# A change to a kernel

A Trainium2 kernel in Tile for eight cores. Each change is traced through the code before it is run; then its result is given, and at the end why.

## The inputs

From the reference program:

~~~python
D_MODEL = 1024
BATCH = 1
SEQ = 512
DEPTH = 2
CHUNK = 64
N_BRANCH = 4
BRANCH_WIDTH = D_MODEL // N_BRANCH
RET_HEADS = 4
RET_DV = BRANCH_WIDTH // RET_HEADS
RET_DK = RET_DV // 2
ATT_HEADS = 4
ATT_DH = BRANCH_WIDTH // ATT_HEADS
ATT_LEFT_CHUNKS = 8
ATT_MAX_REL = 128
GLA_HEADS = 4
GLA_DV = BRANCH_WIDTH // GLA_HEADS
GLA_DK = GLA_DV // 2
GLA_GATE_RANK = 16
GLA_GATE_TAU = 16.0
S5_GROUP = 16
S5_GROUPS = BRANCH_WIDTH // S5_GROUP
S5_STATE = 64
D_FF = ((8 * D_MODEL // 3 + 255) // 256) * 256
DEEPNORM_ALPHA = (2.0 * DEPTH) ** 0.25
DEEPNORM_BETA = (8.0 * DEPTH) ** -0.25
LN_EPS = 1e-5
IN_SIZES = (
    RET_HEADS * RET_DK, RET_HEADS * RET_DK, RET_HEADS * RET_DV, RET_HEADS * RET_DV,
    ATT_HEADS * ATT_DH, ATT_HEADS * ATT_DH, ATT_HEADS * ATT_DH,
    GLA_HEADS * GLA_DK, GLA_HEADS * GLA_DK, GLA_HEADS * GLA_DV, GLA_HEADS * GLA_DV,
    GLA_GATE_RANK,
    BRANCH_WIDTH,
)
IN_WIDTH = sum(IN_SIZES)
~~~

The reference program's inputs, by name, type and shape, before any split over the cores:

~~~text
x: bfloat16 [1, 512, 1024]
w_in: bfloat16 [2, 1024, 2576]
gla_w_a: bfloat16 [2, 16, 128]
gla_b_a: bfloat16 [2, 128]
att_rel_bias: bfloat16 [2, 4, 257]
s5_lambda_re: bfloat16 [2, 16, 64]
s5_lambda_im: bfloat16 [2, 16, 64]
s5_log_dt: bfloat16 [2, 16]
s5_b_re: bfloat16 [2, 16, 64, 16]
s5_b_im: bfloat16 [2, 16, 64, 16]
s5_c_re: bfloat16 [2, 16, 16, 64]
s5_c_im: bfloat16 [2, 16, 16, 64]
s5_d: bfloat16 [2, 256]
s5_w_glu: bfloat16 [2, 256, 256]
s5_b_glu: bfloat16 [2, 256]
w_gate: bfloat16 [2, 4, 1024, 1024]
b_gate: bfloat16 [2, 4, 1024]
w_branch: bfloat16 [2, 4, 256, 1024]
w_out: bfloat16 [2, 1024, 1024]
ln1_g: bfloat16 [2, 1024]
ln1_b: bfloat16 [2, 1024]
w_ffn_gate: bfloat16 [2, 1024, 2816]
w_ffn_up: bfloat16 [2, 1024, 2816]
w_ffn_down: bfloat16 [2, 2816, 1024]
ln2_g: bfloat16 [2, 1024]
ln2_b: bfloat16 [2, 1024]
~~~

## The kernel

This version passes the check below. Parts that the changes do not touch are left out, as marked.

~~~python
import contextlib
import math
import numpy as np
import ml_dtypes
from concourse import mybir
import concourse.bass as bass
BF = mybir.dt.bfloat16
F32 = mybir.dt.float32
ACT = mybir.ActivationFunctionType
OP = mybir.AluOpType
AX = mybir.AxisListType
G8 = [list(range(8))]
ALPHA = (2.0 * 2) ** 0.25
EPS = 1e-5
# ... lines 15 to 34 left out
def _consts():
# ... lines 36 to 38 left out
    ones = np.full((128, 128), 1.0 / 1024)
    dd = (p[:, None] % 32 == p[None, :] % 32) * 1.0
    a2 = 2 * ALPHA
    ahi = float(np.float32(a2).astype(ml_dtypes.bfloat16))
    alo = a2 - ahi
# ... lines 44 to 69 left out
    mk = np.zeros((2, 128, 1))
    mk[0, 0:64] = -1e30
    return _bf(cb), cf, rk.astype(np.float32), rq.astype(np.float32), dm.astype(np.float32), mk.astype(np.float32)
def kernel(tc, ins, outs):
    nc = tc.nc
    V, S, P, T, SP = nc.vector, nc.scalar, nc.gpsimd, nc.tensor, nc.sync
# ... lines 76 to 78 left out
    uu = pid % 2
# ... lines 80 to 86 left out
    pad_d = nc.dram_tensor("rbpad", [2, 512], BF)
    ET = mybir.EngineType
    with contextlib.ExitStack() as st:
# ... lines 90 to 92 left out
        xp = st.enter_context(tc.sbuf_pool(name="xs", bufs=2))
        pp = st.enter_context(tc.psum_pool(name="ps", bufs=8))
        def bank(dt=F32):
            return pp.tile([128, 512 if dt == F32 else 1024], dt, tag="bank", name="bank")
        def act(name, shape, dt=BF, tag=None):
            return ap_.tile(shape, dt, tag=tag or name, name=name)
# ... lines 99 to 104 left out
        def dma(o, i):
            return SP.dma_start(out=o, in_=i)
        def dmg(o, i):
            return P.dma_start(out=o, in_=i)
        def mm(o, lhsT, rhs, start, stop):
            return T.matmul(o, lhsT, rhs, start=start, stop=stop)
        cur = {}
        def warm(n):
            if n:
                b = bank()
                for _ in range(n):
                    mm(b[:], idle[:, 0:128], idle[:], True, True)
        def cc(o, i, **kw):
            c = cur["c"]
            sem = c.sems[cur["n"]]
            cur["n"] += 1
            inc = c.remote_dma_broadcast_einops(o, i, remote_sem=sem, **kw)
            c.wait_inc(sem, inc, acquire=[o])
# ... lines 123 to 130 left out
        ident, jrev, ones = cb[:, 0:128], cb[:, 128:256], cb[:, 256:384]
        dd, ahi, alo = cb[64:128, 384:448], cb[:, 448:576], cb[:, 576:704]
# ... lines 133 to 143 left out
        aqTs = [cst("aqT%d" % l, [66, 256]) for l in range(2)]
# ... lines 145 to 153 left out
        Hs = [cst("H%d" % l, [128, 2, 64]) for l in range(2)]
        for l in range(2):
            src = pad_d[l, :]
# ... lines 157 to 164 left out
        def load_win(l, w, part):
# ... lines 166 to 168 left out
            if part == 0:
                A, C = wt("wA", [128, 8, 128]), wt("wC", [128, 8, 128])
# ... lines 171 to 175 left out
            else:
                D, N = wt("wD", [128, 8, 32]), wt("wN", [128, 8, 256])
# ... lines 178 to 188 left out
        def swap_win(w):
            for d in (w["A"], w["C"]):
                V.tensor_copy(d[:, :, 96:112], d[:, :, 80:96])
                V.tensor_copy(d[:, :, 112:128], d[:, :, 64:80])
        def load_gates(l, w):
            wg = w1("wgate", [128, 4, 8, 128])
            for b in range(4):
                dma(wg[:, b], ins["w_gate"][l, b].rearrange("(k p) c -> p k c", p=128))
            w["wg"] = wg
        def load_mix(l, w):
            war, wgl, ws5 = wt("war", [128, 4, 128]), wt("wgl", [64, 4, 128]), wt("ws5", [128, 2, 128])
            br = ins["w_branch"][l]
            gluP = wt("gluP", [128, 2, 2, 128])
# ... lines 202 to 210 left out
            w.update(war=war, wgl=wgl, ws5=ws5, glu=glu, gluP=gluP)
        def glu_perm(w):
            for q in range(2):
                S.copy(w["gluP"][:, q].rearrange("p m (r i) -> p m r i", i=16), w["glu"][:, q].rearrange("p (r m i) -> p m r i", m=2, i=16))
        def load_out(l, w):
            wo = w1("wout", [128, 8, 1024])
            for k in range(2):
                dma(wo[:, 4 * k:4 * k + 4], ins["w_out"][l, 512 * k:512 * k + 512].rearrange("(k p) c -> p k c", p=128))
            w["wo"] = wo
        def load_ffn(l, w):
            fg, fu, fd = w1("wfg", [128, 8, 352]), w1("wfu", [128, 8, 352]), w1("wfd", [128, 3, 1024])
            for k in range(2):
                dma(fg[:, 4 * k:4 * k + 4], ins["w_ffn_gate"][l, 512 * k:512 * k + 512].rearrange("(k p) c -> p k c", p=128))
                dma(fu[:, 4 * k:4 * k + 4], ins["w_ffn_up"][l, 512 * k:512 * k + 512].rearrange("(k p) c -> p k c", p=128))
            dma(fd[:, 0:2], ins["w_ffn_down"][l, 0:256].rearrange("(k p) c -> p k c", p=128))
            dma(fd[0:96, 2], ins["w_ffn_down"][l, 256:352])
            w.update(fg=fg, fu=fu, fd=fd)
        W = [{}, {}]
        load_win(0, W[0], 0)
        rkT, rqT = cst("rkT", [128, 512], F32), cst("rqT", [128, 256], F32)
        dma(rkT[64:128], rk_d[:, :])
        dma(rqT[64:128], rq_d[bass.ds(uu, 1)].rearrange("a p f -> (a p) f"))
        cf = cst("cf", [128, 271], F32)
        dma(cf[:], cf_d[:, :])
        um, em, kt, gm, gmn = cf[:, 0:128], cf[:, 128:130], cf[:, 130:267], cf[:, 267:269], cf[:, 269:271]
        load_win(0, W[0], 1)
        mk = cst("mk", [128, 1], F32)
        dma(mk[:], mk_d[bass.ds(uu, 1)].rearrange("a p o -> (a p) o"))
        dmT = cst("dmT", [128, 640], F32)
        dma(dmT[:], dm_d[bass.ds(pid, 1)].rearrange("a p f -> (a p) f"))
        load_gates(0, W[0])
        load_mix(0, W[0])
        load_out(0, W[0])
        load_ffn(0, W[0])
        load_win(1, W[1], 0)
        load_win(1, W[1], 1)
        load_mix(1, W[1])
        akT = cst("akT", [66, 512])
        V.memset(akT[64:66, :], 1.0)
        avA = cst("avA", [128, 4, 65])
# ... lines 251 to 268 stand in the diff
        rowsS, rowsM = cst("rowsS", [128, 8], F32), cst("rowsM", [128, 76], F32)
        csT = cst("csT", [128, 2, 2, 16], F32)
        bias_h = cst("biash", [128, 12], F32)
        def rows_s5():
            b = bank(BF)
            T.transpose(b[:, 0:8], rS[:], ident[0:8, 0:8])
            for l in range(2):
                for i in range(2):
                    T.transpose(b[:, 16 + 32 * l + 16 * i:32 + 32 * l + 16 * i], cS[:, l, i, :], ident[0:16, 0:16])
            V.tensor_copy(rowsS[:], b[:, 0:8])
            V.tensor_copy(csT[:].rearrange("p l a i -> p (l a i)"), b[:, 16:80])
        def rows_misc():
            b = bank(BF)
            T.transpose(b[:, 0:76], rM[:], ident[0:76, 0:76])
            V.tensor_copy(rowsM[:], b[:, 0:76])
            V.tensor_scalar(bias_h[:], rowsM[:, 64:76], 0.5, None, OP.mult)
        def prep_gla(l, w):
            bt = bank(BF)
            for k in range(8):
                T.transpose(bt[0:16, 128 * k:128 * k + 128], w["ga"][:, k, :], ident)
            gT = act("gaT", [16, 1024], tag="stt")
            S.copy(gT[:], bt[0:16, :])
            w["gT"] = gT
        def prep_gla2(l, w):
            gT = w["gT"]
            b = bank()
            for k in range(8):
                mm(b[:, 32 * k:32 * k + 32], gT[:, 128 * k:128 * k + 128], wa[:, l, :], True, True)
            V.tensor_copy(w["N"][:, :, 160:192], b[:, 0:256].rearrange("p (k c) -> p k c", c=32))
        def prep_s5(l, w):
# ... lines 299 to 307 left out
            def frac(dst, src):
# ... lines 309 to 355 left out
            bb = act("s5bb", [128, 2, 16], F32)
# ... lines 357 to 361 left out
            def cpow(vr, vi, lo, n, tag):
                re, im = act(tag + "re", [128, n, 16], F32), act(tag + "im", [128, n, 16], F32)
                x1, x2 = act(tag + "x1", [128, n, 16], F32), act(tag + "x2", [128, n, 16], F32)
                sh = [128, n, 16]
                ar = aR[:, lo:lo + n].unsqueeze(2).to_broadcast(sh)
                ai = aI[:, lo:lo + n].unsqueeze(2).to_broadcast(sh)
                br, bi = vr.unsqueeze(1).to_broadcast(sh), vi.unsqueeze(1).to_broadcast(sh)
# ... lines 369 to 378 left out
            re, im = cpow(bb[:, 0], bb[:, 1], 5, 4, "s5u")
            pre = act("s5pre", [128, 2, 4, 2, 16])
            b0 = act("s5b0", [128, 2, 4, 2, 16])
            masked(pre[:, 0], re[:], gm, 4)
            masked(pre[:, 1], im[:], gm, 4)
            for ri in range(2):
                masked(b0[:, ri], bb[:, ri].unsqueeze(1).to_broadcast([128, 4, 16]), gm, 4)
# ... lines 386 to 391 left out
            w.update(pre=pre, b0=b0, MRf=MR, MIf=MI, MR=fl(MR[:, 1:5]), MI=fl(MI[:, 1:5]), MN=fl(MN[:, 1:5]))
        def prep_s5_pe(l, w):
            fl = lambda a: a.rearrange("p j g i -> p (j g i)")
            b = bank(BF)
            SI = wt("s5SI", [128, 2, 128])
            for ri in range(2):
                T.transpose(b[:, 128 * ri:128 * ri + 128], w["pre"][:, ri].rearrange("p j g i -> p (j g i)"), ident)
            V.tensor_copy(SI[:].rearrange("p a c -> p (a c)"), b[:, 0:256])
            b = bank()
            mm(b[:, 0:128], fl(w["b0"][:, 0]), fl(w["MRf"][:, 0:4]), True, False)
            mm(b[:, 0:128], fl(w["b0"][:, 1]), fl(w["MIf"][:, 0:4]), False, True)
            TP = wt("s5TP", [128, 128])
            V.tensor_scalar(TP[:], ident, w["dcol"], None, OP.mult)
            for j in range(4):
                sl = TP[32 * j:32 * j + 32, 32 * j:128]
                V.tensor_tensor(sl, sl, b[32 * j:32 * j + 32, 0:128 - 32 * j], OP.add)
            w.update(SI=SI, TP=TP)
        I32 = mybir.dt.int32
        def rsqrt(v, tag, n):
            y, q = act(tag + "y", [128, n], F32), act(tag + "q", [128, n], F32)
            V.tensor_scalar(y[:].bitcast(I32), v.bitcast(I32), -0.5, 1597463007.0, OP.mult, OP.add)
            V.tensor_tensor(q[:], y[:], y[:], OP.mult)
            V.tensor_tensor(q[:], q[:], v, OP.mult)
# ... lines 415 to 454 stand in the diff
            for a in range(2):
                V.bn_stats(st6[:, a], o[:, a])
                V.bn_aggr(mv[:, a], st6[:, a])
            V.tensor_scalar(rr[:], mv[:, :, 1], EPS, None, OP.add)
            rr = rsqrt(rr[:], "hnr", 2)
            for a in range(2):
                V.tensor_scalar(t[:, a], o[:, a], mv[:, a, 0:1], rr[:, a:a + 1], OP.subtract, OP.mult)
            V.scalar_tensor_tensor(dst, t[:], 0.1875, sg, OP.mult, OP.mult)
        def col_of(i, j):
# ... lines 464 to 517 stand in the diff
            S.activation(az[:], az[:], ACT.Exp, scale=-1.0)
            S.activation(az[:], az[:], ACT.Ln, bias=1.0)
            V.scalar_tensor_tensor(la[:], zb[:], 0.0, az[:], OP.min, OP.subtract)
            pd = bank()
            mm(pd[64:128, 0:256], dd, q64[64:128], True, True)
            qd = act("qd", [128, 256])
            S.copy(qd[64:128], pd[64:128, 0:256])
            V.memset(aqT[64:65, :], 0.0)
            mb = act("mb", [128, 2])
            for a in range(2):
                b = bank()
                for j in (2 * a, 2 * a + 1):
                    r = slice(64 * (j % 2), 64 * (j % 2) + 64)
                    q = aqT[:, 64 * j:64 * j + 64]
                    if j >= 2:
                        mm(b[r, 0:128 * (j - 1)], q[0:66], akT[0:66, 0:128 * (j - 1)], True, True)
                    for i in range(max(0, j - 1), 2 * a + 2):
                        s = min(i, j)
                        mm(b[r, 128 * i:128 * i + 128], q[0:64], akT[0:64, 128 * s:128 * s + 128], True, False)
                        mm(b[r, 128 * i:128 * i + 128], H[:, j - s, :], jrev, False, True)
# ... lines 538 to 540 left out
            for i in range(4):
                o = (rX if i < 2 else rY)[:, [0, 256, 0, 128][i]:][:, 0:64 * (4 - i)]
                mm(o, k64[64:128, 128 * i:128 * i + 128], qd[64:128, 64 * i:256], True, True)
            V.tensor_tensor(PR[:, 0:448], rX[:, 0:448], dmT[:, 0:448], OP.mult)
            V.tensor_tensor(PR[:, 448:640], rY[:, 0:192], dmT[:, 448:640], OP.mult)
            if l == 0:
                prep_s5_pe(0, w)
            pV = bank()
            for i, ri in enumerate((0, 1, 1, 0)):
                mm(pV[:, 128 * i:128 * i + 128], w["SI"][:, ri], u4[:], True, True)
            P1, P2 = act("s5P1", [128, 256], F32), act("s5P2", [128, 256], F32)
            V.tensor_tensor(P1[:], pV[:, 0:256], flat(w["T1"][:]), OP.mult)
            V.tensor_tensor(P2[:], pV[:, 256:512], flat(w["T2"][:]), OP.mult)
            V.tensor_tensor(P1[:], P1[:], P2[:], OP.add)
            V.tensor_tensor_scan(Wt[:, 1:257], flat(w["r4"][:]), P1[:], 0.0, OP.mult, OP.add)
            Q1, Q2 = act("s5Q1", [128, 256]), act("s5Q2", [128, 256])
            V.tensor_tensor(Q1[:], Wt[:, 0:256], flat(w["U1"][:]), OP.mult)
            V.tensor_tensor(Q2[:], Wt[:, 0:256], flat(w["U2"][:]), OP.mult)
# ... lines 559 to 565 stand in the diff
            V.scalar_tensor_tensor(sg[:].rearrange("p a b e -> p (a b e)"), th[:], 1.0, pG[:, 0:256], OP.add, OP.mult)
            b = bank()
            for a in range(2):
                mm(b[64:65, 128 * a:128 * a + 128], mb[:, a:a + 1], ident, True, True)
            V.tensor_copy(aqT[64:65, :], b[64:65, 0:256])
            oar = act("oar", [128, 2, 128])
            ro = bank()
            for j in range(4):
                o = ro[64 * (j % 2):64 * (j % 2) + 64, 64 * (j // 2):64 * (j // 2) + 64]
# ... lines 575 to 588 stand in the diff
                o = (aX if i < 2 else aY)[:, [0, 256, 0, 128][i]:][:, 0:64 * (4 - i)]
                n = min(128, 64 * (4 - i))
                ks = akT[:, 128 * i:128 * i + 128]
                mm(o[:, 0:n], ks[0:65], aqT[0:65, 64 * i:64 * i + n], True, False)
                mm(o[:, 0:n], jrev, H[:].rearrange("p d t -> p (d t)")[:, 0:n], False, True)
                if i < 2:
                    mm(o[:, 128:], ks[0:66], aqT[0:66, 64 * (i + 2):256], True, True)
# ... lines 596 to 603 stand in the diff
            mm(b[:, 0:128], um, la[:].rearrange("p i d -> p (i d)"), True, True)
            kd, kdb = act("kd", [128, 4, 32], F32), act("kdb", [128, 4, 32])
            S.activation(kd[:].rearrange("p i d -> p (i d)"), b[:, 0:128], ACT.Exp)
            V.tensor_tensor(kdb[:], kd[:], gkz[:, :, 0:32], OP.mult)
# ... lines 608 to 614 left out
            mm(y, w["TP"][:], u4[:], True, False)
# ... lines 616 to 620 left out
            S.activation(y2[:], y, ACT.Square)
            S.mul(yq[:], y, 0.25)
            V.tensor_scalar(y2[:], y2[:], 0.044715, 1.0, OP.mult, OP.add)
            V.tensor_tensor(y3[:], y2[:], y, OP.mult)
            S.activation(y3[:], y3[:], ACT.Tanh, scale=math.sqrt(2 / math.pi))
            ys = act("ys", [128, 128])
            V.scalar_tensor_tensor(ys[:], y3[:], 1.0, yq[:], OP.add, OP.mult)
            s5r = bufs["s5r"]
            cc(s5r[:], ys[:], repeat="R (a i) n -> S (R i) a n", sizes={"i": 16})
            ao = bank()
            for j in range(4):
                o = ao[64 * (j % 2):64 * (j % 2) + 64, 65 * (j // 2):65 * (j // 2) + 65]
                for i in range(j + 1):
                    mm(o, PT[:, col_of(i, j):col_of(i, j) + 64], avA[:, i], i == 0, i == j)
            av = ao[:, 0:130].rearrange("p (a e) -> p a e", e=65)
            rc = act("rc", [128, 2], F32)
            V.reciprocal(rc[:], av[:, :, 64])
            for a in range(2):
# ... lines 639 to 646 stand in the diff
                V.scalar_tensor_tensor(stt[:, n], stt[:, n - 1], gn[:, n:n + 1], bu[n % 2][0:32, 64 * (n // 2):64 * (n // 2) + 64], OP.mult, OP.add)
            sto = act("sto", [32, 4, 64])
# ... lines 649 to 655 stand in the diff
            sndA = act("sndA", [128, 256])
# ... lines 657 to 828 stand in the diff
~~~

## The check

Each version is built for the chip and then run in the instruction-level simulator with its race detector on. The run must end, and the outputs must be finite and agree with the reference within bounds. A version can fail by a data race, a semaphore race, a deadlock, NaN or inf, wrong values, a read of memory that it has not written, or a refusal by the build. The simulator fills memory that was never written with NaN and refuses most reads of bytes that still belong to an earlier tile. Tile gives a tile its slot at its first write; tiles of one tag take their slots in the order in which the code first writes them, while other ready work may be reordered; a deadlock over slots is found when the kernel is built.

## Change 1, to the kernel above

~~~diff
--- before.py
+++ after.py
@@ -251,18 +251,21 @@
         V.memset(avA[:, :, 64:65], 1.0)
         Wt = cst("Wt", [128, 257], F32)
         V.memset(Wt[:, 0:1], 0.0)
-        def xtiles():
-            return [xp.tile([128, 8, 4, 64], BF, name="xT%d" % h, tag="xT%d" % h) for h in range(2)]
-        xT = xtiles()
+        def xtiles(name, **kw):
+            return [xp.tile([128, 8, 8, 32], BF, name="%s%d" % (name, h), tag="%s%d" % (name, h), **kw) for h in range(2)]
+        xT = xtiles("xT")
         warm(8)
         for i in range(4):
             b = bank(BF)
             for c in range(8):
                 T.transpose(b[:, 128 * c:128 * c + 128], xin[i // 2][:, i % 2, 128 * c:128 * c + 128], ident)
-            for h in range(2):
-                (V.tensor_copy if h == i % 2 else S.copy)(xT[h][:, 2 * i:2 * i + 2].rearrange("p r c t -> p c r t"), b[:, 512 * h:512 * h + 512].rearrange("p (c r t) -> p c r t", c=4, t=64))
+            for z in range(2):
+                r = 4 * (i % 2)
+                (V.tensor_copy if z == i % 2 else S.copy)(
+                    xT[i // 2][:, r:r + 4, 4 * z:4 * z + 4].rearrange("p r c t -> p c r t"),
+                    b[:, 512 * z:512 * z + 512].rearrange("p (c r t) -> p c r t", c=4, t=32))
         def own_chunk():
-            xo = [xp.tile([128, 4, 64], BF, name="xown%d" % h, tag="xown%d" % h) for h in range(2)]
+            xo = [xp.tile([128, 8, 32], BF, name="xown%d" % h, tag="xown%d" % h) for h in range(2)]
             for h in range(2):
                 V.tensor_copy(xo[h][:].unsqueeze(1), xT[h][:, bass.ds(pid, 1), :, :])
             return [t[:] for t in xo]
@@ -415,40 +418,33 @@
             V.scalar_tensor_tensor(q[:], q[:], -10.0 / 3, q[:], OP.add, OP.mult)
             V.scalar_tensor_tensor(y[:], q[:], 5.0, y[:], OP.add, OP.mult)
             return y
-        def layer_norm(ps, g, bt, send, nwarm):
+        def ln_evac(ps, tag):
+            sh = [128, 8, 32]
+            xb, sq = act("lnx" + tag, sh), act("lnq" + tag, sh)
+            f = ps[:, 0:256].rearrange("p (c t) -> p c t", t=32)
+            S.copy(xb[:], f)
+            S.activation(sq[:], f, ACT.Square)
+            return f, xb, sq
+        def ln_rest(ev, g, bt, tag, xname):
+            f, xb, sq = ev
+            sh = [128, 8, 32]
             bm, be = bank(), bank()
-            for h in range(2):
-                xb, sq = act("lnx%d" % h, [128, 4, 64]), act("lnq%d" % h, [128, 4, 64])
-                f = ps[h][:, 0:256].rearrange("p (c t) -> p c t", t=64)
-                if h == 0:
-                    S.copy(xb[:], f)
-                    S.activation(sq[:], f, ACT.Square)
-                else:
-                    V.tensor_copy(xb[:], f)
-                    V.tensor_tensor(sq[:], xb[:], xb[:], OP.mult)
-                for c in range(4):
-                    mm(bm[:, 0:64], ones, xb[:, c], h == 0 and c == 0, h == 1 and c == 3)
-                for c in range(4):
-                    mm(be[:, 0:64], ones, sq[:, c], h == 0 and c == 0, h == 1 and c == 3)
-            warm(nwarm)
-            m2, vr = act("lnm2", [128, 64], F32), act("lnvr", [128, 64], F32)
-            mu = act("lnmu", [128, 64], F32)
-            V.tensor_copy(mu[:], bm[:, 0:64])
+            for c in range(8):
+                mm(bm[:, 0:32], ones, xb[:, c], c == 0, c == 7)
+            for c in range(8):
+                mm(be[:, 0:32], ones, sq[:, c], c == 0, c == 7)
+            m2, vr, mu = act("lnm2" + tag, [128, 32], F32), act("lnvr" + tag, [128, 32], F32), act("lnmu" + tag, [128, 32], F32)
+            y = act("lny" + tag, sh, F32, tag="s5P1" if tag == "0" else "s5P2")
+            V.tensor_copy(mu[:], bm[:, 0:32])
             S.activation(m2[:], mu[:], ACT.Square)
-            sh = [128, 4, 64]
-            y = [act("lny%d" % h, sh, F32, tag="s5P%d" % (h + 1)) for h in range(2)]
-            sub = lambda h: V.tensor_tensor(y[h][:], ps[h][:, 0:256].rearrange("p (c t) -> p c t", t=64), mu[:].unsqueeze(1).to_broadcast(sh), OP.subtract)
-            sub(0)
-            V.scalar_tensor_tensor(vr[:], be[:, 0:64], 4 * EPS, m2[:], OP.add, OP.subtract)
-            sub(1)
-            ry = rsqrt(vr[:], "lnr", 64)
-            for h in range(2):
-                V.scalar_tensor_tensor(y[h][:], y[h][:], 0.375, ry[:].unsqueeze(1).to_broadcast(sh), OP.mult, OP.mult)
-                x = xp.tile([128, 4, 64], BF, name="xown%d" % h, tag="xown%d" % h)
-                for c in range(4):
-                    k = 4 * h + c
-                    V.tensor_scalar(x[:, c], y[h][:, c], g[:, k:k + 1], bt[:, k:k + 1], OP.mult, OP.add)
-                send(h, x)
+            V.tensor_tensor(y[:], f, mu[:].unsqueeze(1).to_broadcast(sh), OP.subtract)
+            V.scalar_tensor_tensor(vr[:], be[:, 0:32], 4 * EPS, m2[:], OP.add, OP.subtract)
+            V.tensor_tensor(y[:], y[:], g.unsqueeze(2).to_broadcast(sh), OP.mult)
+            ry = rsqrt(vr[:], "lnr" + tag, 32)
+            V.scalar_tensor_tensor(y[:], y[:], 0.375, ry[:].unsqueeze(1).to_broadcast(sh), OP.mult, OP.mult)
+            x = xp.tile(sh, BF, name=xname, tag=xname)
+            V.tensor_tensor(x[:], y[:], bt.unsqueeze(2).to_broadcast(sh), OP.add)
+            return x
         def head_norm(o, sg, dst):
             st6, mv, rr = act("hn6", [128, 2, 6], F32), act("hnmv", [128, 2, 2], F32), act("hnr", [128, 2], F32)
             t = act("hnt", [128, 2, 64], F32)
@@ -464,54 +460,67 @@
             return [0, 256, 448, 576][i] + 64 * (j - i)
         def flat(a):
             return a.rearrange("p a n -> p (a n)")
-        def layer(l, w, xT, xown, bufs):
+        def layer_state(l, w, xT):
+            return dict(l=l, w=w, xT=xT, pA=bank(), pC=bank(), pB=bank(), xo=[],
+                        rv=act("rv", [128, 4, 64]), gv=act("gv", [128, 4, 64]), gkz=act("gkz", [128, 4, 64], F32),
+                        gt=act("gt", [128, 4, 512]))
+        def proj(z, h):
+            w, x = z["w"], z["xT"][h]
+            xo = act("xo%d" % h, [128, 8, 2, 64])
+            xv = x[:].rearrange("p (a b) c t -> p b a c t", b=2)
+            for b in range(2):
+                V.tensor_copy(xo[:, :, :, 32 * b:32 * b + 32].rearrange("p c j t -> p j c t"), xv[:, b, bass.ds(uu, 2, 2)])
+            z["xo"].append(xo)
+            for c in range(8):
+                mm(z["pA"][:, 256 * h:256 * h + 256], w["A"][:, c], x[:, :, c, :], c == 0, c == 7)
+            for c in range(8):
+                mm(z["pC"][:, 128 * h:128 * h + 128], w["C"][:, c], xo[:, c].rearrange("p j t -> p (j t)"), c == 0, c == 7)
+        def proj_s5(z, h):
+            w, x = z["w"], z["xT"][h]
+            for c in range(8):
+                xq = x[:, :, c, :].rearrange("p r (n j) -> p r n j", j=4)
+                for j in range(4):
+                    mm(z["pB"][32 * j:32 * j + 32, 64 * h:64 * h + 64], w["B"][:, c], xq[:, :, :, j], c == 0, c == 7)
+        def proj_nat(z, i):
+            w, x = z["w"], z["xT"][i // 2]
+            b = bank()
+            for c in range(8):
+                for r in range(4):
+                    mm(b[32 * r:32 * r + 32, 0:256], x[:, 4 * (i % 2) + r, c, :], w["N"][:, c], c == 0, c == 7)
+            S.copy(z["gkz"][:, i], b[:, 128:192])
+            S.copy(z["gv"][:, i], b[:, 192:256])
+            S.copy(z["rv"][:, i], b[:, 0:64])
+            S.copy(avA[:, i, 0:64], b[:, 64:128])
+        def mix_gate(z, br, h):
+            l = z["l"]
+            b = bank()
+            for c in range(8):
+                mm(b[:, 0:256], z["w"]["wg"][:, br, c], z["xT"][h][:, :, c, :], c == 0, c == 7)
+            tg = act("gtmp%d" % (br % 2), [128, 256], F32)
+            S.activation(tg[:], b[:, 0:256], ACT.Tanh, bias=bias_h[:, 4 * l + br:4 * l + br + 1], scale=0.5)
+            S.activation(z["gt"][:, br, 256 * h:256 * h + 256], tg[:], ACT.Identity, bias=1.0)
+        def proj_evac(z):
+            l, w = z["l"], z["w"]
+            pA, pC, aqT = z["pA"], z["pC"], aqTs[l]
+            S.copy(akT[0:64, :], pA[0:64, :])
+            z["k64"] = k64 = act("k64", [128, 512])
+            V.tensor_tensor(k64[64:128], pA[64:128, :], rkT[64:128], OP.mult)
+            S.mul(aqT[0:64, :], pC[0:64, 0:256], 0.125)
+            z["q64"] = q64 = act("q64", [128, 256])
+            V.tensor_tensor(q64[64:128], pC[64:128, 0:256], rqT[64:128], OP.mult)
+        def residual(xown):
+            b = bank()
+            xf = xown.rearrange("p c t -> p (c t)")
+            mm(b[:, 0:256], ahi, xf, True, False)
+            mm(b[:, 0:256], alo, xf, False, False)
+            return b
+        def branches(z, bufs):
+            l, w, gt = z["l"], z["w"], z["gt"]
             aqT, H = aqTs[l], Hs[l]
-            def xs(c):
-                return xT[c // 4][:, :, c % 4, :]
-            xoh = [act("xo%d" % h, [128, 4, 4, 64]) for h in range(2)]
-            for h in range(2):
-                V.tensor_copy(xoh[h][:].rearrange("p c j t -> p j c t"), xT[h][:, bass.ds(uu, 4, 2), :, :])
-            def xo(c):
-                return xoh[c // 4][:, c % 4].rearrange("p j t -> p (j t)")
-            if l == 0:
-                swap_win(w)
-            pA = bank()
-            for c in range(8):
-                mm(pA[:], w["A"][:, c], xs(c), c == 0, c == 7)
-            S.copy(akT[0:64, :], pA[0:64, :])
-            k64 = act("k64", [128, 512])
-            V.tensor_tensor(k64[64:128], pA[64:128, :], rkT[64:128], OP.mult)
-            pC = bank()
-            for c in range(8):
-                mm(pC[:, 0:256], w["C"][:, c], xo(c), c == 0, c == 7)
-            S.mul(aqT[0:64, :], pC[0:64, 0:256], 0.125)
-            q64 = act("q64", [128, 256])
-            V.tensor_tensor(q64[64:128], pC[64:128, 0:256], rqT[64:128], OP.mult)
-            if l == 0:
-                prep_gla(0, w)
-                rows_s5()
-                prep_s5(0, w)
-                V.tensor_scalar(H[:, 0, :], H[:, 0, :], mk[:, 0:1], None, OP.add)
-            pB = bank()
-            for c in range(8):
-                xq = xs(c).rearrange("p r (n j) -> p r n j", j=4)
-                for j in range(4):
-                    mm(pB[32 * j:32 * j + 32, 0:128], w["B"][:, c], xq[:, :, :, j], c == 0, c == 7)
+            k64, q64, rv, gv, gkz = z["k64"], z["q64"], z["rv"], z["gv"], z["gkz"]
+            xoh = z["xo"]
             u4 = act("u4", [128, 128])
-            V.tensor_copy(u4[:], pB[:, 0:128])
-            if l == 0:
-                prep_gla2(0, w)
-            rv, gv = act("rv", [128, 4, 64]), act("gv", [128, 4, 64])
-            gkz = act("gkz", [128, 4, 64], F32)
-            for i in range(4):
-                b = bank()
-                for c in range(8):
-                    for z in range(2):
-                        mm(b[64 * z:64 * z + 64, 0:256], xT[c // 4][:, 2 * i + z, c % 4, :], w["N"][:, c], c == 0, c == 7)
-                S.copy(gkz[:, i], b[:, 128:192])
-                S.copy(gv[:, i], b[:, 192:256])
-                S.copy(rv[:, i], b[:, 0:64])
-                S.copy(avA[:, i, 0:64], b[:, 64:128])
+            V.tensor_copy(u4[:], z["pB"][:, 0:128])
             zb, la, az = act("zb", [128, 4, 32], F32), act("la", [128, 4, 32], F32), act("az", [128, 4, 32], F32)
             V.tensor_tensor(zb[:], gkz[:, :, 32:64], ba[:, l].unsqueeze(1).to_broadcast([128, 4, 32]), OP.add)
             S.activation(az[:], zb[:], ACT.Abs)
@@ -559,7 +568,7 @@
             pG = bank()
             for a in range(2):
                 for c in range(8):
-                    mm(pG[:, 128 * a:128 * a + 128], xoh[c // 4][:, c % 4, 2 * a:2 * a + 2, :].rearrange("p j t -> p (j t)"), w["G"][:, c], c == 0, c == 7)
+                    mm(pG[:, 128 * a:128 * a + 128], xoh[a][:, c].rearrange("p j t -> p (j t)"), w["G"][:, c], c == 0, c == 7)
             th = act("sth", [128, 256])
             S.activation(th[:], pG[:, 0:256], ACT.Tanh, scale=0.5)
             sg = act("sg", [128, 2, 2, 64])
@@ -575,14 +584,6 @@
                 for i in range(j + 1):
                     mm(o, PR[:, col_of(i, j):col_of(i, j) + 64], rv[:, i], i == 0, i == j)
             head_norm(ro[:, 0:128].rearrange("p (a e) -> p a e", e=64), sg[:, :, 0, :], oar[:, :, 64:128])
-            gt = act("gt", [128, 4, 512])
-            def mix_gate(br):
-                b = bank()
-                for c in range(8):
-                    mm(b[:], w["wg"][:, br, c], xs(c), c == 0, c == 7)
-                tg = act("gtmp", [128, 512], F32)
-                S.activation(tg[:], b[:], ACT.Tanh, bias=bias_h[:, 4 * l + br:4 * l + br + 1], scale=0.5)
-                S.activation(gt[:, br], tg[:], ACT.Identity, bias=1.0)
             aX, aY = bank(), bank()
             PT = act("PT", [128, 640])
             for i in range(4):
@@ -596,8 +597,9 @@
             S.activation(PT[:, 0:448], aX[:, 0:448], ACT.Exp)
             S.activation(PT[:, 448:640], aY[:, 0:192], ACT.Exp)
             pD = bank()
-            for c in range(8):
-                mm(pD[0:32, 0:256], w["D"][:, c], xo(c), c == 0, c == 7)
+            for a in range(2):
+                for c in range(8):
+                    mm(pD[0:32, 128 * a:128 * a + 128], w["D"][:, c], xoh[a][:, c].rearrange("p j t -> p (j t)"), c == 0, c == 7)
             gq = act("gq", [32, 256])
             S.mul(gq[:], pD[0:32, 0:256], 32 ** -0.5)
             b = bank()
@@ -639,8 +641,8 @@
                 V.tensor_scalar(oar[:, a, 0:64], av[:, a, 0:64], rc[:, a:a + 1], None, OP.mult)
             bu = [bank(), bank()]
             for i in range(4):
-                for z in range(2):
-                    mm(bu[z][0:32, 64 * i:64 * i + 64], kdb[64 * z:64 * z + 64, i], gv[64 * z:64 * z + 64, i], True, True)
+                for y in range(2):
+                    mm(bu[y][0:32, 64 * i:64 * i + 64], kdb[64 * y:64 * y + 64, i], gv[64 * y:64 * y + 64, i], True, True)
             stt = act("stt", [32, 8, 64], F32)
             V.tensor_copy(stt[:, 0], bu[0][0:32, 0:64])
             for n in range(1, 8):
@@ -649,7 +651,9 @@
             V.tensor_copy(sto[:], stt[:, bass.ds(uu, 4, 2), :])
             if l == 0:
                 rows_misc()
-            mix_gate(1)
+            fill = z["fill"]
+            for g in fill[0]:
+                mix_gate(z, *g)
             b = bank(BF)
             for a in range(2):
                 T.transpose(b[:, 128 * a:128 * a + 128], oar[:, a], ident)
@@ -657,172 +661,217 @@
             S.copy(sndA[:], b[:, 0:256])
             oA, oG = bufs["oA"], bufs["oG"]
             cc(oA[:], sndA[:], repeat="R p f -> S p R f")
-            mix_gate(0)
+            for g in fill[1]:
+                mix_gate(z, *g)
             go = bank()
             for j in range(4):
                 mm(go[64 * (j % 2):64 * (j % 2) + 64, 64 * (j // 2):64 * (j // 2) + 64], gq[:, 64 * j:64 * j + 64], sto[:, j], True, True)
             og = act("og", [128, 2, 64])
             head_norm(go[:, 0:128].rearrange("p (a e) -> p a e", e=64), sg[:, :, 1, :], og[:])
-            mix_gate(3)
+            for g in fill[2]:
+                mix_gate(z, *g)
             if l == 0:
                 glu_perm(w)
-            o5 = act("o5", [128, 2, 4, 128])
-            s5v = s5r[:].rearrange("p (j q) n -> p q j n", q=2)
-            for m in range(2):
-                b = bank()
-                for q in range(2):
-                    mm(b[:], w["gluP"][:, q, m], s5v[:, q], q == 0, q == 1)
-                tg = act("tglu", [128, 4, 128])
-                S.activation(tg[:], b[:].rearrange("p (j n) -> p j n", j=4), ACT.Tanh, bias=bias_h[:, 8 + 2 * l + m:9 + 2 * l + m], scale=1.0)
-                V.scalar_tensor_tensor(o5[:, m], tg[:], 1.0, s5v[:, m], OP.add, OP.mult)
+            o5 = [s5_glu(z, bufs, 0)]
             b = bank(BF)
             for a in range(2):
                 T.transpose(b[0:64, 128 * a:128 * a + 128], og[:, a], ident)
             sndG = act("sndG", [64, 256])
             S.copy(sndG[:], b[0:64, 0:256])
             cc(oG[:], sndG[:], repeat="R p f -> S p R f")
-            mix_gate(2)
-            if l == 0:
-                load_gates(1, W[1])
-            mx = act("mx", [128, 512])
-            def nat(o, lo):
-                return lambda h: o[lo:lo + 64, 2 * h:2 * h + 2, :].rearrange("p u (j t) -> p j u t", t=64)
+            o5.append(s5_glu(z, bufs, 1))
+            for g in fill[3]:
+                mix_gate(z, *g)
+            return o5
+        def s5_glu(z, bufs, h):
+            l, w = z["l"], z["w"]
+            s5v = bufs["s5r"][:].rearrange("p (j q) n -> p q j n", q=2)[:, :, :, 64 * h:64 * h + 64]
+            o5 = act("o5%d" % h, [128, 2, 4, 64])
+            for m in range(2):
+                b = bank()
+                for q in range(2):
+                    mm(b[:, 0:256], w["gluP"][:, q, m], s5v[:, q], q == 0, q == 1)
+                tg = act("tglu%d" % h, [128, 4, 64])
+                S.activation(tg[:], b[:, 0:256].rearrange("p (j n) -> p j n", j=4), ACT.Tanh, bias=bias_h[:, 8 + 2 * l + m:9 + 2 * l + m], scale=1.0)
+                V.scalar_tensor_tensor(o5[:, m], tg[:], 1.0, s5v[:, m], OP.add, OP.mult)
+            return o5
+        def mix(z, bufs, o5, h):
+            l, w, gt, oA, oG = z["l"], z["w"], z["gt"], bufs["oA"], bufs["oG"]
+            def nat(o, lo, k):
+                return o[lo:lo + 64, 2 * k:2 * k + 2, 128 * h:128 * h + 128].rearrange("p u (j t) -> p j u t", t=64)
             def gated(br, b, evac):
-                mt = act("mt%d" % br, [128, 512], tag=("tf", "tglu", "sfm", "mt3")[br])
+                mt = act("mt%d" % br, [128, 256], tag=("tf0", "tf1", "sfm0", "sfm1")[br])
+                g = gt[:, br, 256 * h:256 * h + 256]
                 if evac:
-                    S.copy(mt[:], b[:])
-                    V.tensor_tensor(mt[:], mt[:], gt[:, br], OP.mult)
+                    S.copy(mt[:], b[:, 0:256])
+                    V.tensor_tensor(mt[:], mt[:], g, OP.mult)
                 else:
-                    V.tensor_tensor(mt[:], b[:], gt[:, br], OP.mult)
+                    V.tensor_tensor(mt[:], b[:, 0:256], g, OP.mult)
                 return mt
             b1, b0 = bank(), bank()
-            for h in range(4):
-                mm(b1[:], w["war"][0:64, h], nat(oA, 0)(h), h == 0, h == 3)
-                mm(b0[:], w["war"][64:128, h], nat(oA, 64)(h), h == 0, h == 3)
+            for k in range(4):
+                mm(b1[:, 0:256], w["war"][0:64, k], nat(oA, 0, k), k == 0, k == 3)
+                mm(b0[:, 0:256], w["war"][64:128, k], nat(oA, 64, k), k == 0, k == 3)
             b3 = bank()
             for q in range(2):
-                mm(b3[:], w["ws5"][:, q], o5[:, q].rearrange("p j n -> p n j"), q == 0, q == 1)
+                mm(b3[:, 0:256], w["ws5"][:, q], o5[:, q].rearrange("p j n -> p n j"), q == 0, q == 1)
             b2 = bank()
-            for h in range(4):
-                mm(b2[:], w["wgl"][:, h], nat(oG, 0)(h), h == 0, h == 3)
-            warm(7)
+            for k in range(4):
+                mm(b2[:, 0:256], w["wgl"][:, k], nat(oG, 0, k), k == 0, k == 3)
             m1, m0 = gated(1, b1, False), gated(0, b0, True)
             V.tensor_tensor(m1[:], m1[:], m0[:], OP.add)
             m3 = gated(3, b3, True)
             V.tensor_tensor(m3[:], m3[:], m1[:], OP.add)
             m2 = gated(2, b2, False)
+            mx = act("mx%d" % h, [128, 256])
             V.tensor_tensor(mx[:], m3[:], m2[:], OP.add)
-            mr = bufs["mr"]
-            cc(mr[:], mx[:].rearrange("p (s f) -> p s f", f=64), rearrange="R p S f -> S p R f")
-            def residual(xown):
-                bb = []
-                for h in range(2):
-                    b = bank()
-                    xf = xown[h].rearrange("p c t -> p (c t)")
-                    mm(b[:, 0:256], ahi, xf, True, False)
-                    mm(b[:, 0:256], alo, xf, False, False)
-                    bb.append(b)
-                return bb
-            b = residual(xown)
+            cc(bufs["mr"][h][:], mx[:].rearrange("p (s f) -> p s f", f=32), rearrange="R p S f -> S p R f")
+        def wout(z, bufs, xown, h):
+            b = residual(xown[h])
+            w, mr = z["w"], bufs["mr"][h]
             for c in range(8):
                 for k in range(8):
-                    mm(b[c // 4][:, 64 * (c % 4):64 * (c % 4) + 64], w["wo"][:, k, 128 * c:128 * c + 128], mr[:, k], False, c % 4 == 3 and k == 7)
-            if l == 0:
-                load_out(1, W[1])
-            x1 = []
-            x1T = bufs["x1T"]
-            def send1(h, x):
-                x1.append(x[:])
-                cc(x1T[h][:].rearrange("p r c t -> p r (c t)"), x[:].rearrange("p c t -> p (c t)"), repeat="R p f -> S p R f")
-            lnc = [rowsM[:, 16 * i + 8 * l:16 * i + 8 * l + 8] for i in range(4)]
-            layer_norm(b, lnc[0], lnc[1], send1, 14)
-            hid = act("hid", [128, 3, 512])
-            pair = []
-            for m in range(2):
-                pair.append((bank(), bank()))
-            for h in range(2):
-                for m in range(2):
-                    for k, nm in enumerate(("fg", "fu")):
-                        for c in range(4):
-                            mm(pair[m][k][:], w[nm][:, 4 * h + c, 128 * m:128 * m + 128], x1T[h][:, :, c, :], h == 0 and c == 0, h == 1 and c == 3)
-            def glu_ffn(m, n, bg, bu2):
-                tf = act("tf", [128, 512])
-                ti = S.activation(tf[0:n], bg[0:n], ACT.Tanh, scale=0.5)
-                sf = act("sfm", [128, 512])
-                V.scalar_tensor_tensor(sf[0:n], tf[0:n], 1.0, bg[0:n], OP.add, OP.mult)
-                return ti, V.tensor_tensor(hid[0:n, m], sf[0:n], bu2[0:n], OP.mult)
-            glu_ffn(0, 128, *pair[0])
-            glu_ffn(1, 128, *pair[1])
+                    mm(b[:, 32 * c:32 * c + 32], w["wo"][:, k, 128 * c:128 * c + 128], mr[:, k], False, c == 7 and k == 7)
+            return ln_evac(b, str(h))
+        def lnw(l, i):
+            return rowsM[:, 16 * i + 8 * l:16 * i + 8 * l + 8]
+        def ln1(z, bufs, ev, h):
+            x = ln_rest(ev, lnw(z["l"], 0), lnw(z["l"], 1), str(h), "xown%d" % h)
+            cc(bufs["x1T"][h][:].rearrange("p r c t -> p r (c t)"), x[:].rearrange("p c t -> p (c t)"), repeat="R p f -> S p R f")
+            return x[:]
+        def ffn_up(z, bufs, hid, m, h):
+            w, x = z["w"], bufs["x1T"][h]
+            n = 128 if m < 2 else 96
             bg, bu2 = bank(), bank()
-            for k, (bk, nm) in enumerate(((bg, "fg"), (bu2, "fu"))):
+            for bk, nm in ((bg, "fg"), (bu2, "fu")):
                 for c in range(8):
-                    mm(bk[0:96], w[nm][:, c, 256:352], x1T[c // 4][:, :, c % 4, :], c == 0, c == 7)
-            ai, vi = glu_ffn(2, 96, bg, bu2)
-            if l == 0:
-                prep_gla(1, W[1])
-            fr = bufs["fr"]
-            fs = [act("fs%d" % i, [128, 8, n, 64]) for i, n in enumerate((4, 2, 2))]
-            b2 = residual(x1)
-            for i, (c0, nc_) in enumerate(((0, 4), (4, 2), (6, 2))):
-                for k in range(nc_):
-                    c = c0 + k
-                    b = bank()
+                    mm(bk[0:n, 0:256], w[nm][:, c, 128 * m:128 * m + n], x[:, :, c, :], c == 0, c == 7)
+            tf, sf = act("tf%d" % (m % 2), [128, 256]), act("sfm%d" % (m % 2), [128, 256])
+            ai = S.activation(tf[0:n], bg[0:n, 0:256], ACT.Tanh, scale=0.5)
+            V.scalar_tensor_tensor(sf[0:n], tf[0:n], 1.0, bg[0:n, 0:256], OP.add, OP.mult)
+            return ai, V.tensor_tensor(hid[0:n, m], sf[0:n], bu2[0:n, 0:256], OP.mult)
+        def ffn_down(z, bufs, hid, h):
+            w = z["w"]
+            fs = act("fs%d" % h, [128, 8, 8, 32])
+            for k in range(4):
+                b = bank()
+                for c in (2 * k, 2 * k + 1):
                     for m in range(3):
                         n = 128 if m < 2 else 96
-                        mm(b[:], w["fd"][0:n, m, 128 * c:128 * c + 128], hid[0:n, m], m == 0, m == 2)
-                    src = b[:].rearrange("p (s t) -> p s t", t=64)
-                    (S.copy if c % 2 else V.tensor_copy)(fs[i][:, :, k, :], src)
-                cc(fr[i][:].rearrange("p r c t -> p r (c t)"), fs[i][:].rearrange("p r c t -> p r (c t)"), rearrange="R p S f -> S p R f")
-            if l == 0:
-                load_ffn(1, W[1])
-                with tc.issue_after(ai.ins), tc.issue_after(vi.ins):
-                    swap_win(W[1])
-                    V.tensor_scalar(Hs[1][:, 0, :], Hs[1][:, 0, :], mk[:, 0:1], None, OP.add)
-                    prep_gla2(1, W[1])
-                    prep_s5(1, W[1])
-                    glu_perm(W[1])
-            for i, (c0, nc_) in enumerate(((0, 4), (4, 2), (6, 2))):
-                if i == 1 and l == 1:
-                    warm(4)
-                for r in range(8):
-                    mm(b2[c0 // 4][:, 64 * (c0 % 4):64 * (c0 % 4 + nc_)], ident, fr[i][:, r].rearrange("p c t -> p (c t)"), False, r == 7 and i != 1)
-            x2 = []
-            if l == 0:
-                x2T = bufs["x2T"]
-                def send2(h, x):
-                    x2.append(x[:])
-                    cc(x2T[h][:].rearrange("p r c t -> p r (c t)"), x[:].rearrange("p c t -> p (c t)"), repeat="R p f -> S p R f")
-            else:
-                fa = bufs["fa"]
-                ov = out[0].rearrange("(r t) (h z f) -> h z t r f", t=64, h=2, z=2)
-                def send2(h, x):
-                    b = bank(BF)
-                    for c in range(4):
-                        T.transpose(b[64 * (c // 2):64 * (c // 2) + 64, 128 * (c % 2):128 * (c % 2) + 128], x[:, c], ident)
-                    fin = act("fin%d" % h, [128, 256], tag="lnq%d" % h)
-                    V.tensor_copy(fin[:], b[:, 0:256])
-                    cc(fa[h][:], fin[:], repeat="R p f -> S p R f")
-                    for z in range(2):
-                        dma(ov[h, z], fa[h][64 * z:64 * z + 64])
-            layer_norm(b2, lnc[2], lnc[3], send2, 14 if l == 0 else 0)
-            if l == 0:
-                prep_s5_pe(1, W[1])
-            return (x2T, x2) if l == 0 else None
+                        mm(b[:, 256 * (c % 2):256 * (c % 2) + 256], w["fd"][0:n, m, 128 * c:128 * c + 128], hid[0:n, m], m == 0, m == 2)
+                (S.copy if k % 2 else V.tensor_copy)(
+                    fs[:, :, 2 * k:2 * k + 2, :].rearrange("p s c t -> p c s t"),
+                    b[:].rearrange("p (c s t) -> p c s t", c=2, t=32))
+            cc(bufs["fr"][h][:].rearrange("p r c t -> p r (c t)"), fs[:].rearrange("p r c t -> p r (c t)"), rearrange="R p S f -> S p R f")
+        def ffn_sum(z, bufs, x1, h):
+            b = residual(x1)
+            for r in range(8):
+                mm(b[:, 0:256], ident, bufs["fr"][h][:, r].rearrange("p c t -> p (c t)"), False, r == 7)
+            return ln_evac(b, str(h))
+        ov = out[0].rearrange("(h r t) (z f) -> h z t r f", h=2, t=32, z=4)
+        def ln2(z, bufs, ev, h):
+            x = ln_rest(ev, lnw(z["l"], 2), lnw(z["l"], 3), str(h), "xown%d" % h)
+            if z["l"] == 0:
+                cc(bufs["x2T"][h][:].rearrange("p r c t -> p r (c t)"), x[:].rearrange("p c t -> p (c t)"), repeat="R p f -> S p R f")
+                return x[:]
+            b = bank(BF)
+            for c in range(8):
+                T.transpose(b[32 * (c // 2):32 * (c // 2) + 32, 128 * (c % 2):128 * (c % 2) + 128], x[:, c], ident)
+            fin, fa = act("fin%d" % h, [128, 256], tag="lnq%d" % h), bufs["fa"][h]
+            V.tensor_copy(fin[:], b[:, 0:256])
+            cc(fa[:], fin[:], repeat="R p f -> S p R f")
+            for q in range(4):
+                dma(ov[h, q], fa[32 * q:32 * q + 32])
         xown = own_chunk()
+        z = None
         for l in range(2):
+            w = W[l]
             bufs = dict(
                 s5r=act("s5r", [128, 8, 128]), oA=act("oA", [128, 8, 256]), oG=act("oG", [64, 8, 256]),
-                mr=act("mr", [128, 8, 64]), fr=[act("fr%d" % i, [128, 8, n, 64]) for i, n in enumerate((4, 2, 2))],
-                x1T=[xp.tile([128, 8, 4, 64], BF, name="x1T%d" % h, tag="x1T%d" % h, bufs=1) for h in range(2)])
+                mr=[act("mr%d" % h, [128, 8, 32]) for h in range(2)], fr=[act("fr%d" % h, [128, 8, 8, 32]) for h in range(2)],
+                x1T=xtiles("x1T", bufs=1))
             if l == 0:
-                bufs["x2T"] = xtiles()
+                bufs["x2T"] = xtiles("xT")
             else:
                 bufs["fa"] = [xp.tile([128, 8, 256], BF, name="fa%d" % h, tag="xT%d" % h) for h in range(2)]
             sh = []
             for v in bufs.values():
                 sh += [t[:] for t in v] if isinstance(v, list) else [v[:]]
-            with tc.collective(replica_groups=G8, shared_outs=sh, sems=12) as c:
+            with tc.collective(replica_groups=G8, shared_outs=sh, sems=11) as c:
                 cur["c"], cur["n"] = c, 0
-                r = layer(l, W[l], xT, xown, bufs)
-            if r is not None:
-                xT, xown = r
+                if l == 0:
+                    z = layer_state(0, w, xT)
+                    swap_win(w)
+                    proj(z, 0)
+                    proj(z, 1)
+                    proj_evac(z)
+                    prep_gla(0, w)
+                    rows_s5()
+                    prep_s5(0, w)
+                    V.tensor_scalar(Hs[0][:, 0, :], Hs[0][:, 0, :], mk[:, 0:1], None, OP.add)
+                    proj_s5(z, 0)
+                    proj_s5(z, 1)
+                    prep_gla2(0, w)
+                    for i in range(4):
+                        proj_nat(z, i)
+                    z["fill"] = [[(1, 0), (0, 0)], [(3, 0), (2, 0)], [(1, 1)], [(0, 1)]]
+                    rest = [(3, 1), (2, 1)]
+                else:
+                    proj(z, 1)
+                    proj_evac(z)
+                    proj_s5(z, 1)
+                    proj_nat(z, 2)
+                    proj_nat(z, 3)
+                    z["fill"] = [[(1, 1)], [(0, 1)], [(3, 1)], []]
+                    rest = [(2, 1)]
+                o5 = branches(z, bufs)
+                mix(z, bufs, o5[0], 0)
+                for g in rest:
+                    mix_gate(z, *g)
+                if l == 0:
+                    load_gates(1, W[1])
+                mix(z, bufs, o5[1], 1)
+                ev0 = wout(z, bufs, xown, 0)
+                warm(2)
+                x1 = [ln1(z, bufs, ev0, 0)]
+                ev1 = wout(z, bufs, xown, 1)
+                if l == 0:
+                    load_out(1, W[1])
+                warm(3)
+                x1.append(ln1(z, bufs, ev1, 1))
+                warm(4)
+                hid = [act("hid%d" % h, [128, 3, 256]) for h in range(2)]
+                for m in range(3):
+                    ai, vi = ffn_up(z, bufs, hid[0], m, 0)
+                if l == 0:
+                    prep_gla(1, W[1])
+                ffn_down(z, bufs, hid[0], 0)
+                if l == 0:
+                    with tc.issue_after(ai.ins), tc.issue_after(vi.ins):
+                        swap_win(W[1])
+                        V.tensor_scalar(Hs[1][:, 0, :], Hs[1][:, 0, :], mk[:, 0:1], None, OP.add)
+                        prep_gla2(1, W[1])
+                        prep_s5(1, W[1])
+                        glu_perm(W[1])
+                ffn_up(z, bufs, hid[1], 0, 1)
+                ffn_up(z, bufs, hid[1], 1, 1)
+                ev0 = ffn_sum(z, bufs, x1[0], 0)
+                ffn_up(z, bufs, hid[1], 2, 1)
+                x2 = [ln2(z, bufs, ev0, 0)]
+                ffn_down(z, bufs, hid[1], 1)
+                if l == 0:
+                    load_ffn(1, W[1])
+                    prep_s5_pe(1, W[1])
+                    z1 = layer_state(1, W[1], bufs["x2T"])
+                    proj(z1, 0)
+                    proj_s5(z1, 0)
+                    ev1 = ffn_sum(z, bufs, x1[1], 1)
+                    proj_nat(z1, 0)
+                    x2.append(ln2(z, bufs, ev1, 1))
+                    proj_nat(z1, 1)
+                    for br in range(4):
+                        mix_gate(z1, br, 0)
+                    xown, z = x2, z1
+                else:
+                    ev1 = ffn_sum(z, bufs, x1[1], 1)
+                    ln2(z, bufs, ev1, 1)
~~~

### Trace

1. The hunks in order.
 - xT becomes two token halves [128, 8, 8, 32]; the input evacuation and `own_chunk` follow.
 - `layer_norm` splits into `ln_evac` and `ln_rest`, one bank per token half.
 - `layer` splits into `layer_state`, `proj`, `proj_s5`, `proj_nat`, `mix_gate`, `proj_evac`, `residual` and `branches`; pA, pC and pB live in a dict.
 - pG and pD index `xoh[a]`; the old `mix_gate` goes; `bu` loops over `y`.
 - The tail is halved (`s5_glu`, `mix`, `wout`, `ffn_*`, `ln2`), with tags ending 0/1; sems go 12 to 11.
 - The main loop starts layer 1's half 0 inside layer 0's collective.

2. Input layout. For i=0, z=0, columns 0:512 are read as (c=4, r=4, t=32) into `xT[0][:, 0:4, 0:4]`; for i=3, z=1 the target is `xT[1][:, 4:8, 4:8]`. Token 128i+32r+t lands in half i//2 at chunk 4(i%2)+r, so all 8 chunks and 8 feature blocks are written. `own_chunk` takes chunk pid, tokens 256h+32pid. That agrees with `mx` split by f=32: core s receives columns 32s of half h.

3. Does `xo` pick the right chunks? `xv` is p b a c t with a=4, and `bass.ds(uu, 2, 2)` gives a=uu, uu+2, at most 3. The global 64-chunks are 4h+uu and 4h+uu+2, so j=2h and 2h+1. pC writes columns 128h, and pG and pD use `xoh[a]` at columns 128a. Source and destination are both [128, 2, 8, 32]; shapes close.

4. PSUM groups. Can the second half's `start` in pA spoil the first? The Trainium skill's PSUM page says that `first_mm` clears bits over the bank and leaves data. Half 0 (columns 0:256) has had its c=7 matmul before half 1's c=0, and nothing accumulates on it later. Two TensorE accesses to a bank keep queue order. pB uses quadrants 32j with c outer and j inner: the clear for j=1 stays in its own quadrant. `proj_nat` does likewise with quadrants 32r, K=128 from partition 0, so a single row tile serves the bank. `ffn_down` runs m=0..2 for the even c, then for the odd c; sequential groups.

5. `wout`: `mm(b[:, 0:256], ahi, xf, True, False)` sets bits on 256 columns, `alo` adds, then 64 matmuls add at 32c with start False. `ffn_sum` adds eight `ident` products over the same columns and stops at r=7. No other start touches either bank.

6. Banks: could eight slots deadlock? pA, pC and pB of layer 1 are first written in layer 0's tail and held until layer 1's `proj_evac` and the u4 copy. More than eight bank tiles may follow while they are held, which would be fatal if a slot were bound to position modulo eight. The old code held two residual banks of `b2` across the eight `ffn_down` banks and then read them, so slots come from whichever are free. Worst count: the three, ffn_sum's bank, one for `proj_nat`, then bm and be: 7. `mix` needs four, `ffn_up` two beside `ev0`. Under first-write order each new bank can find a slot whose readers precede it.

7. Collective semaphores. s5r, oA, oG make 3; mr0, mr1 reach 5; x1T reaches 7; fr0, fr1 reach 9; x2T (or fa in layer 1) reaches 11. Indices 0 to 10 fit `sems=11`. The old code had 12 sems for 11 sends: s5r, oA, oG, mr, two x1T, three fr, two x2T. Each shared output there had one visible send, so the twelfth was spare. Each wait still has its own semaphore, and all cores issue the same order.

8. Are gate values ready? `bias_h` is written by `rows_misc`, called just before `fill[0]`. Layer 0: fills give halves 0 of branches 1, 0, 3, 2, then (1,1), (0,1); `rest` gives (3,1), (2,1) before `mix(…, 1)`. Layer 1: four half-0 gates run in layer 0's tail with `z1`, whose l=1 selects columns 4 to 7; the fills and `rest` give half 1. `load_gates(1, W[1])` follows all eight layer-0 gates and precedes the `z1` gates.

9. Weights for early layer 1. `proj(z1, 0)` reads A and C after `swap_win(W[1])`; `proj_nat(z1, 0)` reads N after `prep_gla2(1, W[1])` filled 160:192. Both were issued earlier in program order, and reads of those bytes carry tracked dependencies. `issue_after` edges point back to `ffn_up` m=2 of half 0: no cycle. `load_ffn(1)` follows the last `ffn_down` of layer 0; `load_out(1)` follows both `wout`.

10. Slots shared by tag. Tags xT0/xT1 hold xT, x2T, then fa in xT's slot; the last layer-0 reads of xT are gates before `mix(…, 1)`. `xown` has two slots: x2 takes own_chunk's after both `wout`. In `mix`, tags tf1, tf0, sfm1, sfm0 hold m1, m0, m3, m2, all consumed by `mx` before half 1 writes them. `fin` takes lnq after be's matmuls. `lny` fits s5P1 at 1 KiB. gt, rv, gv and avA are rewritten only after layer 0's readers, as tracked WAR.

11. Branch tails. `s5v[..., 64h:64h+64]` is [128, 2, 4, 64]; order n·4+j in `b3` matches u4, where column 64h+n holds token 256h+4n+j. `nat` takes columns 128h, j=2h, 2h+1, and p j u t gives chunks 4h to 4h+3. Row tiles 0 and 64 write different banks b1 and b0. `y` as loop name comes after its last visible use as PSUM; `z` stays a dict in every printed line of `branches`, and lines 608-614 and 616-620 are left out.

12. LayerNorm: (f−mu)·g·0.375·ry+bt equals the old product reordered. The tensor_tensor on `f` has one PSUM input; S and V on that bank are serialised by Tile. Broadcast of `g.unsqueeze(2)` is [128, 8, 32].

13. Output: c goes to partitions 32(c//2), columns 128(c%2), so quadrant q holds features 256q on. `ov[h, q]` is [32, 8, 256], equal to `fa[32 * q:32 * q + 32]`. All 128 partitions of `fin` are written.

14. Space: the split tags keep their size in total (fs 8 KiB, hid 3, gtmp 2 as before), and mt3 disappears. No growth to sum.

15. Forecast: no fault followed through. The riskiest new access is pA of layer 1, held across the collective boundary; the free-slot behaviour of step 6 and the finished first group of step 4 close it. The change is expected to pass.

Verdict before the run: it passes the check (chance of passing: 80 in 100).

### Result

The version passed the check.

## Why change 1 passed

A near version was refused by the build:

~~~text
ValueError: Not enough space for pool "xs" with 26 kb per partition, max_allocated=0 in MemoryType.SB. There was 23.8125 kb per partition left
Pool allocated at kernel.py:93
~~~

From that version to this one:

~~~diff
--- before.py
+++ after.py
@@ -701,5 +701,5 @@
                 return o[lo:lo + 64, 2 * k:2 * k + 2, 128 * h:128 * h + 128].rearrange("p u (j t) -> p j u t", t=64)
             def gated(br, b, evac):
-                mt = act("mt%d%d" % (br, h), [128, 256])
+                mt = act("mt%d" % br, [128, 256], tag=("tf0", "tf1", "sfm0", "sfm1")[br])
                 g = gt[:, br, 256 * h:256 * h + 256]
                 if evac:
~~~

The change holds because token halves, rows, columns and PSUM groups agree, and because its footprint still fits SBUF. Space was the tightest place shown.

The near version gave every gated product its own tag, `mt = act("mt%d%d" % (br, h), [128, 256])`. Four branches and two halves make eight tags of 256 × 2 = 512 B, 4 KiB per partition if each tag has one slot. The message names the pool "xs": it needed 26 KiB and found 23.8125, 2.1875 KiB short. The 26 recounts from the code: xT0 and xT1 are 4 KiB with two slots (16), x1T0 and x1T1 4 KiB with one (8), xown0 and xown1 512 B with two (2).

The passing line, `tag=("tf0", "tf1", "sfm0", "sfm1")[br]`, reuses slots of the same 512 B that `ffn_up` needs anyway. It takes back 4 KiB, so 27.8125 are likely left, 1.8125 to spare.

Reuse is safe: `mx` reads m3, m2 and what came from m1 and m0 before the next writer of a tag, and Tile orders rewrites after readers. The deciding rule comes from the message (pools must fit the partition) and the code's tags.

On a chip. No chip run of this version is shown, and a pass in the simulator leaves that open.

The trace in hindsight. The forecast was right. Steps 2 to 5 and 7 to 13 decide it, closing layout, groups, semaphores and slots. Step 14's end, "No growth to sum", recounts: fs 8, hid 3 and gtmp 2 KiB stay, mt3's 1 KiB goes. It does not say that the tags chosen in `gated` make this so; separate ones would add 4 KiB, and step 15 names another risk. Step 6's free-slot choice is an inference from the old code; the build's success settles that no slot deadlock exists. Step 11 leaves `y` and `z` in left-out lines open; the pass settles them for the simulator.

To carry over. When a change splits tiles into halves or gives temporaries their own names, count tags times slots times bytes against what is freed: a pool built after them can lose its room, and sharing a tag with a same-sized, already dead tile avoids it.
